# Two-layer trunk with gated, attention and state-space mixers and feed-forward

A Trainium2 kernel in Tile, and a series of changes to it. Each change is traced through the code, then its result is given.

For each of two layers the kernel runs `mixers` (a gated spatial branch, attention and a state-space branch) and then `mlp`, both adding into the resident activations `x`. Weights are streamed by `sp.dma_start` into `raw` tiles and split by `split` into F32R high and low parts, so that each block is the sum of three matmul products in PSUM. `entry` starts the first blocks of a stage on the unnormalised activations prepared by `Early`; `settle` later multiplies by the norm factor and adds the shift, while `modulated` builds the normalised chunks `h` for the remaining blocks. PSUM is divided into three `acc`, three `mx`, one `yi` and one `yy` bank, and short-lived rows go through four `ck` slots. Ordering comes from tile dependencies: a tile takes its slot at its first write and gives it back after its last access.

## The inputs

The reference program's inputs, by name, type and shape:

~~~text
x_prompt: float32 [1, 256, 1024]
x_sample: float32 [8, 16, 1024]
c_prompt: float32 [1, 1024]
c_sample: float32 [8, 1024]
cache_attn_k: float32 [2, 8, 128, 2, 64]
cache_attn_v: float32 [2, 8, 128, 2, 64]
state_ssm: float32 [2, 8, 16, 64, 128]
state_conv: float32 [2, 8, 3, 1536]
w_ada: float32 [2, 1024, 6144]
b_ada: float32 [2, 6144]
g_mix: float32 [2, 1024]
w_in: float32 [2, 1024, 7440]
sinks: float32 [2, 8]
conv_w: float32 [2, 4, 1536]
conv_b: float32 [2, 1536]
dt_bias: float32 [2, 16]
a_log: float32 [2, 16]
d_skip: float32 [2, 16]
ssm_norm_w: float32 [2, 1024]
gm_ln_g: float32 [2, 512]
gm_ln_b: float32 [2, 512]
gm_w_s: float32 [2, 4, 128, 128]
gm_b_s: float32 [2, 4, 128]
w_attn_o: float32 [2, 512, 1024]
w_ssm_o: float32 [2, 1024, 1024]
w_gm_o: float32 [2, 512, 1024]
w_out: float32 [2, 1024, 1024]
g_ff: float32 [2, 1024]
w_ff1: float32 [2, 1024, 4096]
w_ff2: float32 [2, 4096, 1024]
g_final: float32 [1024]
~~~

## The kernel

This version passes the check below. Parts that the changes do not touch are left out, as marked.

~~~python
import math
from contextlib import ExitStack
import numpy as np
import concourse.bass as bass
import concourse.tile as tile
from concourse import mybir
from concourse._compat import with_exitstack
F32 = mybir.dt.float32
F32R = mybir.dt.float32r
AF = mybir.ActivationFunctionType
ALU = mybir.AluOpType
AX = mybir.AxisListType
L = 2
D = 1024
T = 384
NC = 10
TM = T + NC
NP = 256
KD = 8
U = 1024
UKV = 544
EPS = 1e-6
GC = math.sqrt(2.0 / math.pi)
NEG = -1e30
AHEAD = 1000
SPARE = [[12 + 6 * n for n in range(12)] + [83 + a * n for n in range(b)] for a, b in ((5, 12), (7, 4))]
def _layout(*fields):
    at, out = 0, {}
    for name, width in fields:
        out[name] = (at, width)
        at += width
    return out, at
SM, SMW = _layout(
# ... lines 34 to 36 left out
CN, CNW = _layout(
# ... lines 38 to 40 left out
GM, GMW = _layout(("ln_g", 512), ("ln_b", 512), ("bs", 512), ("wp", 512), ("ws", 512))
GROUPS, NU = _layout(
    ("gu", 4), ("gv", 4), ("q", 4), ("xbc", 12), ("gm", 12), ("attn", 12), ("z", 8), ("ssm", 16), ("out", 8), ("ff1", 32), ("ff2", 32),
)
XBC = [0, 1, 2, 3, 8, 10, 4, 5, 6, 7, 9, 11]
ADA = [(k, 8 + k) for k in range(8)] + [(k, k + 1) for k in range(16, 24, 2)] + [(24 + k, 32 + k) for k in range(8)] + [(k, k + 1) for k in range(40, 48, 2)]
@with_exitstack
def trunk_kernel(ctx, tc, x_in, c_in, w_ada, sm_in, gf_in, cn_in, wst, wkv, gmc, kc_in, vc_in, hs_in, cs_in,
# ... lines 49 to 51 left out
    cpool = ctx.enter_context(tc.tile_pool(name="cpool", bufs=1))
    wpool = ctx.enter_context(tc.tile_pool(name="wpool", bufs=1))
    pspool = ctx.enter_context(tc.tile_pool(name="pspool", bufs=1, space=bass.MemoryType.PSUM))
    ids = [0]
    def nm(s):
        ids[0] += 1
        return f"{s}{ids[0]}"
    def psum(tag, bufs):
        return pspool.tile([128, 512], F32, tag=tag, name=nm(tag), bufs=bufs)
    def acc():
        return psum("acc", 3)
    def mx():
        return psum("mx", 3)
    def yi():
        return psum("yi", 1)
    def yy():
        return psum("yy", 1)
    def mm(out, lhsT, rhs, start, stop):
        pe.matmul(out, lhsT, rhs, start=start, stop=stop, skip_group_check=True)
    def one(shape, name):
        return cpool.tile(list(shape), F32, name=name)
# ... lines 73 to 78 left out
    s1r = cpool.tile([128, 128], F32R, name="s1r")
# ... lines 80 to 91 left out
    def const(name):
        o, w = CN[name]
        return cn[:, o:o + w]
    ident, t1, t1s, s1, s1s, sel = (const(n) for n in ("ident", "t1", "t1s", "s1", "s1s", "sel"))
    cos, sin = (const(n).rearrange("p (i d) -> p i d", i=3) for n in ("cos", "sin"))
    def small(l, name):
        o, w = SM[name]
        return sm[:, l, o:o + w]
    def transpose(out, in_):
        pe.transpose(out, in_, ident)
    def raw_tile():
        return wpool.tile([128, U], F32, tag="raw", name=nm("raw"), bufs=4)
    def hot():
        return tc.high_priority(offset=AHEAD)
    def split(raw, n, place=None, bufs=4):
        hi = (place or wpool).tile([128, U], F32R, tag="whi", name=nm("whi"), bufs=bufs)
        lo = (place or wpool).tile([128, U], F32R, tag="wlo", name=nm("wlo"), bufs=bufs)
        with hot():
            act.copy(hi[:, :n], raw[:, :n])
            dve.tensor_tensor(lo[:, :n], raw[:, :n], hi[:, :n].bitcast(F32), ALU.subtract)
        return hi[:, :n], lo[:, :n]
    class Stream:
        def __init__(self, l):
            self.l, self.at, self.n, self.ready, self.part = l, {}, 0, [], iter(())
        def unit(self, group, *place):
            if self.ready:
                return self.ready.pop(0)
            n = self.at.get(group, 0)
            self.at[group] = n + 1
            self.n += 1
            if self.n in SPARE[self.l]:
                self.part = ada(*flow[self.l].pop(0))
            next(self.part, None)
            r = raw_tile()
            sp.dma_start(out=r[:, :U], in_=wst[self.l, GROUPS[group][0] + n])
            return split(r, U, *place)
        def fetch(self, group):
            self.ready.append(self.unit(group))
    def f_block(out, w, acts, k0, nk, nk_all):
        whi, wlo = w
        for k in range(nk):
            a, b = whi[:, k * 128:(k + 1) * 128], wlo[:, k * 128:(k + 1) * 128]
            hi, lo = acts[k0 + k]
            mm(out, a, hi, k0 + k == 0, False)
            mm(out, a, lo, False, False)
            mm(out, b, hi, False, k0 + k == nk_all - 1)
    def f_blocks(outs, ws, acts):
        for k in range(KD):
            f_chunk(outs, ws, acts, k)
    def f_chunk(outs, ws, acts, k):
        c = slice(k * 128, (k + 1) * 128)
        hi, lo = acts[k]
        for out, (whi, wlo) in zip(outs, ws):
            mm(out, whi[:, c], hi, k == 0, False)
            mm(out, wlo[:, c], hi, False, False)
        for out, (whi, wlo) in zip(outs, ws):
            mm(out, whi[:, c], lo, False, k == KD - 1)
    def t_group(outs, units, n, kper, acts):
        k = 0
        for whi, wlo in units:
            for kk in range(kper):
                a, b = whi[:, kk * n:(kk + 1) * n], wlo[:, kk * n:(kk + 1) * n]
                hi, lo = acts[k]
                for i in range(3):
                    c = slice(i * 128, (i + 1) * 128)
                    mm(outs[i][:, :n], hi[:, c], a, k == 0, False)
                    mm(outs[i][:, :n], lo[:, c], a, False, False)
                    mm(outs[i][:, :n], hi[:, c], b, False, k == KD - 1)
                k += 1
    def bc(ap, shape, axis):
        return ap.unsqueeze(axis).to_broadcast(list(shape))
    def bt(ap):
        return bc(ap, (128, 8, 16), 2)
    def smp(ap):
        return ap.rearrange("p (b t) -> p b t", b=8)
    def to_hl(hi, lo, t):
        act.copy(hi, t)
        dve.tensor_tensor(lo, t, hi.bitcast(F32), ALU.subtract)
    mod = {}
    def ada(l, a, b, raws=raw_tile, bank=acc):
        if l not in mod:
            mod[l] = cpool.tile([128, 48, NC], F32, tag="mod", name=nm("mod"), bufs=2)
# ... lines 174 to 178 left out
        for u in range(2):
            for k in range(4):
                mm(p[32 * k:32 * k + 32, 0:256], sc[:, 4 * u + k, :], w[u][:, k * 256:(k + 1) * 256], u == 0, u == 1)
        s = ck()[:, 0:256]
        dve.tensor_copy(s, p[:, 0:256])
        yield
        for j in range(2):
            transpose(p[:, 256 + j * 128:384 + j * 128], s[:, j * 128:(j + 1) * 128])
        t = wpool.tile([128, 2, NC], F32, tag="adar", name=nm("adar"), bufs=2)
        dve.tensor_reduce(t, p[:, 256:512].rearrange("p (c k n) -> p c n k", c=2, k=4)[:, :, 0:NC], AX.X, ALU.add)
        two = slice(a, b + 1, b - a)
        dve.tensor_tensor(mod[l][:, two, :], t, bc(small(l, "b_ada")[:, two], (128, 2, NC), 2), ALU.add)
    def finish(step):
        for _ in step:
            pass
    flow = [[(0, *p) for p in ADA[8:]] + [(1, *p) for p in ADA[:8]], [(1, *p) for p in ADA[8:]]]
    def ck():
        return wpool.tile([128, T], F32, tag="ck", name=nm("ck"), bufs=4)
    class Norm:
        def __init__(self):
            self.n, self.parts = 0, []
        def add(self, ap, last_tanh=True):
            t = wpool.tile([128, T], F32, tag="sqa", name=nm("sqa"), bufs=1) if self.n == 0 else ck()
            if self.n < KD - 1:
                act.activation(t, ap, AF.Square)
            else:
                act.activation(t[:, :NP], ap[:, :NP], AF.Square)
                pool.tensor_tensor(t[:, NP:], ap[:, NP:], ap[:, NP:], ALU.mult)
            self.n += 1
            if self.n == 6 and last_tanh:
                act.activation(wpool.tile([128, 1], F32, tag="root", name=nm("root"), bufs=1), t[:, 0:1], AF.Sqrt)
            if 1 < self.n < KD:
                dve.tensor_tensor(self.parts[0], self.parts[0], t, ALU.add)
            else:
                self.parts.append(t)
        def rstd(self, eps):
            p = mx()
            v, r = p[:, 400:403], p[:, :T]
            for j, a in enumerate(self.parts):
                for i in range(3):
                    mm(v[:, i:i + 1], a[:, i * 128:(i + 1) * 128], ones[:, 0:1], j + i == 0, j + i == 3)
            d = wpool.tile([128, 3], F32, tag="sd", name=nm("sd"), bufs=2)
            act.activation(d, v, AF.Sqrt, bias=eps, scale=1.0 / D)
            dve.reciprocal(d, d)
            g = ck()
            for i in range(3):
                c = slice(i * 128, (i + 1) * 128)
                if i == 1:
                    act.mul(g[:, c], ident, d[:, i:i + 1])
                else:
                    dve.tensor_scalar(g[:, c], ident, d[:, i:i + 1], None, ALU.mult)
                mm(r[:, c], ones, g[:, c], True, True)
            return r
    def hchunks(width=T):
        return [
            (wpool.tile([128, TM], F32R, tag="hhi", name=nm("hhi"), bufs=KD)[:, :width],
             wpool.tile([128, TM], F32R, tag="hlo", name=nm("hlo"), bufs=KD)[:, :width])
            for _ in range(KD)
        ]
    def modulated(l, k, rstd, which, gname, out, place):
        hi, lo = out
        c = which * 24 + k
        shift, scale = mod[l][:, c, :], mod[l][:, c + 8, :]
        a = wpool.tile([128, NC], F32, tag="amod", name=nm("amod"), bufs=4)
        dve.tensor_scalar(a, scale, 1.0, small(l, gname)[:, k:k + 1], ALU.add, ALU.mult)
        t = place()[:, :T]
        dve.tensor_tensor(t, x[:, k, :], rstd, ALU.mult)
        s = smp(t[:, NP:])
        pool.tensor_tensor(s, s, bt(a[:, 1:9]), ALU.mult)
        pool.tensor_tensor(s, s, bt(shift[:, 1:9]), ALU.add)
        act.activation(hi[:, :NP], t[:, :NP], AF.Identity, bias=shift[:, 0:1], scale=a[:, 0:1])
        dve.tensor_scalar(t[:, :NP], t[:, :NP], a[:, 0:1], shift[:, 0:1], ALU.mult, ALU.add)
        act.copy(hi[:, NP:], t[:, NP:])
        dve.tensor_tensor(lo, t, hi.bitcast(F32), ALU.subtract)
    class Early:
        def __init__(self, l, which, gname, acts):
            self.l, self.which, self.gname, self.acts = l, which, gname, acts
        def add(self, k):
            hi, lo = self.acts[k]
            c = self.which * 24 + k
            a = wpool.tile([128, NC], F32, tag="amod", name=nm("amod"), bufs=4)
            dve.tensor_scalar(a, mod[self.l][:, c + 8, :], 1.0, small(self.l, self.gname)[:, k:k + 1], ALU.add, ALU.mult)
            s = wpool.tile([128, 128 + NC], F32, tag="rs", name=nm("rs"), bufs=2)
            pool.tensor_tensor(smp(s[:, 0:128]), smp(x[:, k, NP:]), bt(a[:, 1:9]), ALU.mult)
            pool.tensor_copy(s[:, 128:], mod[self.l][:, c, :])
            act.activation(hi[:, :NP], x[:, k, :NP], AF.Identity, scale=a[:, 0:1])
            act.copy(hi[:, NP:], s)
            dve.scalar_tensor_tensor(lo[:, :NP], x[:, k, :NP], a[:, 0:1], hi[:, :NP].bitcast(F32), ALU.mult, ALU.subtract)
            pool.tensor_tensor(lo[:, NP:], s, hi[:, NP:].bitcast(F32), ALU.subtract)
    def settle(p, rstd):
        t = ck()
        s = wpool.tile([128, NC], F32, tag="adat", name=nm("adat"), bufs=2)
        with hot():
            act.copy(s, p[:, T:TM])
            dve.tensor_tensor(t, p[:, :T], rstd, ALU.mult)
            dve.tensor_scalar(t[:, :NP], t[:, :NP], s[:, 0:1], None, ALU.add)
            pool.tensor_tensor(smp(t[:, NP:]), smp(t[:, NP:]), bt(s[:, 1:9]), ALU.add)
        return t
    def entry(l, norm, which, early, place, group):
        ps = [yi(), yy(), mx(), mx()]
        outs = [p[:, :TM] for p in ps]
        f_blocks(outs[:2], [streams[l].unit(group) for _ in range(2)], early.acts)
        with tc.high_priority(offset=2 * AHEAD):
            rstd = norm.rstd(eps1)
        rs = wpool.tile([128, T], F32, tag="sqa", name=nm("sqa"), bufs=1)
        act.copy(rs, rstd)
        h = hchunks()
        def full(k):
            with tc.high_priority(offset=2 * AHEAD):
                modulated(l, k, rstd, which, early.gname, h[k], place)
        apart = which == 1
        if apart:
            for k in range(KD):
                full(k)
        ws = [streams[l].unit(group) for _ in range(2)]
        for k in range(KD):
            f_chunk(outs[2:], ws, early.acts, k)
            if not apart:
                full(k)
        return h, (settle(p, rs) for p in ps)
    def residual(p, k, g):
        t = wpool.tile([128, 128 + NC], F32, tag="rs", name=nm("rs"), bufs=2)[:, 0:128]
        dve.tensor_tensor(smp(t), smp(p[:, NP:T]), bt(g[:, k, 1:9]), ALU.mult)
        dve.scalar_tensor_tensor(x[:, k, :NP], p[:, :NP], g[:, k, 0:1], x[:, k, :NP], ALU.mult, ALU.add)
        dve.tensor_tensor(x[:, k, NP:], x[:, k, NP:], t, ALU.add)
    th = ck()[:, 0:256].rearrange("p (k n) -> p k n", k=KD)
    act.activation(th, sc, AF.Tanh, scale=0.5)
    dve.scalar_tensor_tensor(sc, th, 1.0, sc, ALU.add, ALU.mult)
    dve.tensor_scalar(sc, sc, 0.5, None, ALU.mult)
    streams = [Stream(l) for l in range(L)]
    with tc.tile_pool(name="start", bufs=1) as start:
        def early():
            return start.tile([128, U], F32, tag="early", name=nm("early"), bufs=14)
        norm = Norm()
        for k in range(KD):
            norm.add(x[:, k, :])
        finish(ada(0, 0, 8, early, mx))
        rstd = norm.rstd(eps1)
        h0, first, ws = hchunks(), [acc(), acc(), acc(), yy()], []
        for k in range(KD):
            if k:
                finish(ada(0, k, 8 + k, early, mx))
            modulated(0, k, rstd, 0, "g_mix", h0[k], lambda: start.tile([128, T], F32, tag="h", name=nm("h"), bufs=6))
            if k > 1 and k < 6:
                ws.append(streams[0].unit("gu", start, 4))
            if k == 5:
                for j in range(k):
                    f_chunk([p[:, :T] for p in first], ws, h0, j)
            if k > 4:
                f_chunk([p[:, :T] for p in first], ws, h0, k)
    sp.dma_start(out=gfin, in_=gf_in)
    dve.tensor_copy(s1r, s1)
    def mixers(l, pa, st, h, first):
        def tm(dt=F32):
            return pa.tile([128, 512], dt, tag="tm", name=nm("tm"), bufs=14)
        def quad(dt=F32, width=T):
            return pa.tile([128, 4, TM], dt, tag="quad", name=nm("quad"), bufs=4)[:, :, :width]
        def wide(shape):
            return pa.tile([128, *shape], F32, tag="wide", name=nm("wide"), bufs=3)
        def tiny(shape):
            return pa.tile([128, *shape], F32, tag="tiny", name=nm("tiny"), bufs=8)
        def single(shape, name, dt=F32):
            return pa.tile([128, *shape], dt, tag=name, name=nm(name), bufs=1)
        cols = [slice(i * 128, (i + 1) * 128) for i in range(3)]
        def gelu2(out, p, n):
            a = tm()[:, :n]
            with hot():
                act.activation(a, p, AF.Square)
                dve.tensor_scalar(a, a, GC * 0.044715, GC, ALU.mult, ALU.add)
                dve.tensor_tensor(a, a, p, ALU.mult)
                act.activation(a, a, AF.Tanh)
                dve.scalar_tensor_tensor(out, a, 1.0, p, ALU.add, ALU.mult)
        u = quad()
        for c, p in enumerate(first):
            gelu2(u[:, c], p[:, :T], T)
        outs = [mx() for _ in range(3)]
        t_group(outs, [st.unit("gv") for _ in range(4)], 512, 2, h)
        gml = [tm() for _ in range(5)]
        for n, t in enumerate(gml):
            sp.dma_start(out=t, in_=gmc[l, :, n * 512:(n + 1) * 512])
        lg, lb, gbs, wp, ws = gml
        for w, mk in ((wp, t1), (ws, t1s)):
            wv = w.rearrange("p (g t) -> p g t", g=4)
            pool.tensor_tensor(wv, wv, bc(mk, (128, 4, 128), 1), ALU.mult)
        vg = []
        for i in range(3):
            v = tm()
            gelu2(v, outs[i], 512)
            st6 = tiny((6,))
            mv = tiny((2,))
            dve.bn_stats(st6, v)
            dve.bn_aggr(mv, st6)
            vg.append((v, mv))
        for v, mv in vg:
            act.activation(mv[:, 1:2], mv[:, 1:2], AF.Sqrt, bias=eps4)
            dve.reciprocal(mv[:, 1:2], mv[:, 1:2])
            dve.tensor_scalar(v, v, mv[:, 0:1], mv[:, 1:2], ALU.subtract, ALU.mult)
            pool.tensor_tensor(v, v, lg, ALU.mult)
            pool.tensor_tensor(v, v, lb, ALU.add)
        sp.dma_start(out=gv_out[l], in_=vg[2][0])
        outs = [acc() for _ in range(3)]
        units = []
        for n in range(4):
            r = raw_tile()
            sp.dma_start(out=r[:, :UKV], in_=wkv[l, n])
            units.append(split(r, UKV))
        t_group(outs, units, 272, 2, h)
        kv = single((3, 272), "kv")
        for i in range(3):
            with hot():
                act.copy(kv[:, i, :], outs[i][:, :272])
        dt, dta = single((3, 16), "dt"), single((3, 16), "dta")
        nega, raw, e, z, z2 = tiny((16,)), tiny((3, 16)), tiny((3, 16)), tiny((3, 16)), tiny((3, 16))
        act.activation(nega, small(l, "a_log"), AF.Exp)
        dve.tensor_tensor(raw, kv[:, :, 256:272], bc(small(l, "dt_bias"), (128, 3, 16), 1), ALU.add)
        dve.scalar_tensor_tensor(e, raw, -1.0, raw, ALU.mult, ALU.min)
        act.activation(e, e, AF.Exp)
# ... lines 396 to 406 left out
        dtr = single((2, 3, 16), "dtr", F32R)
        to_hl(dtr[:, 0], dtr[:, 1], dta)
        dsel = single((144,), "dsel")
        dve.tensor_tensor(
            dsel[:, 0:128].rearrange("p (b h) -> p b h", b=8), bc(dta[:, 2], (128, 8, 16), 1), bc(sel, (128, 8, 16), 2), ALU.mult)
        dve.tensor_copy(dsel[:, 128:144], dta[:, 1])
        outs = [mx() for _ in range(3)]
        t_group(outs, [st.unit("q") for _ in range(4)], 512, 2, h)
        qs = [tm() for _ in range(3)]
        for i in range(3):
            with hot():
                act.mul(qs[i], outs[i], 0.125)
        def rope(src, heads, i):
            v = src.rearrange("p (h d) -> p h d", d=64)
            x1, x2 = v[:, :, 0:8], v[:, :, 8:16]
            c, s = bc(cos[:, i], (128, heads, 8), 1), bc(sin[:, i], (128, heads, 8), 1)
            t = [pa.tile([128, 8, 8], F32, tag="rt", name=nm("rt"), bufs=4) for _ in range(4)]
            for dst, a, b in zip(t, (x1, x2, x2, x1), (c, s, c, s)):
                pool.tensor_tensor(dst[:, :heads], a, b, ALU.mult)
            pool.tensor_tensor(x1, t[0][:, :heads], t[1][:, :heads], ALU.subtract)
            pool.tensor_tensor(x2, t[2][:, :heads], t[3][:, :heads], ALU.add)
        for i in range(3):
# ... lines 429 to 439 left out
        def sums():
            p = mx()
            two = dta[:, 0:2].rearrange("p i h -> p (i h)")
            for o, w, r in ((0, t1, two), (32, t1s, dta[:, 2]), (48, s1, two), (80, s1s, dta[:, 2]), (96, ones, dsel)):
                mm(p[:, o:o + r.shape[1]], w, r, True, True)
            act.activation(ex, p[:, 0:240], AF.Exp)
        qT = wide((4, NP))
        qTs = tm().rearrange("p (b g q) -> p b g q", b=8, g=4)
        kT = single((T,), "kT")
        def turn_k():
            p = mx()
            for i in range(3):
                transpose(p[:, cols[i]], kv[:, i, 0:128])
            act.copy(kT, p[:, :T])
        def turn_q(i):
            p = mx()
            for g in range(4):
                transpose(p[:, g * 128:(g + 1) * 128], qs[i][:, g * 128:(g + 1) * 128])
            if i < 2:
                act.copy(qT[:, :, cols[i]], p.rearrange("p (g t) -> p g t", g=4))
            else:
                act.copy(qTs.rearrange("p b g q -> p g b q"), p.rearrange("p (g b q) -> p g b q", g=4, b=8))
        ghi, glo = quad(F32R), quad(F32R)
        gm = [(ghi[:, g], glo[:, g]) for g in range(4)]
        def mix(i):
            gb = gbs.rearrange("p (g t) -> p g t", g=4)
            w = ws if i == 2 else wp
            p = mx()
            for g in range(4):
                c = slice(g * 128, (g + 1) * 128)
                mm(p[:, c], vg[i][0][:, c], w[:, c], True, True)
            t = tm()
            tv = t.rearrange("p (g t) -> p g t", g=4)
            if i < 2:
                dve.tensor_tensor(t, p, gbs, ALU.add)
            else:
                dve.tensor_tensor(
                    t.rearrange("p (g b q) -> p g b q", g=4, b=8), p.rearrange("p (g b q) -> p g b q", g=4, b=8),
                    bc(gb[:, :, 0:16], (128, 4, 8, 16), 2), ALU.add)
            dve.scalar_tensor_tensor(tv, u[:, :, cols[i]], 0.5, tv, ALU.mult, ALU.mult)
            to_hl(ghi[:, :, cols[i]], glo[:, :, cols[i]], tv)
        ahi, alo = quad(F32R), quad(F32R)
        def softmax_rows(pt, n, sink, e):
            m, den, es = tiny((4,)), tiny((4,)), tiny((4,))
            dve.tensor_reduce(m[:, :n], pt, AX.X, ALU.max)
            dve.tensor_tensor(m[:, :n], m[:, :n], sink, ALU.max)
            dve.tensor_scalar(m[:, :n], m[:, :n], -1.0, None, ALU.mult)
            dve.tensor_tensor(es[:, :n], m[:, :n], sink, ALU.add)
            act.activation(es[:, :n], es[:, :n], AF.Exp)
            for g in range(n):
                act.activation(e[:, g], pt[:, g], AF.Exp, bias=m[:, g:g + 1], accum_out=den[:, g:g + 1])
            dve.tensor_tensor(den[:, :n], den[:, :n], es[:, :n], ALU.add)
            dve.reciprocal(den[:, :n], den[:, :n])
            return den[:, :n]
        def scores(i, g0, ng, nk):
            pk = [mx().rearrange("p (g k) -> p g k", g=ng) for _ in range(2)]
            for kh in range(2):
                r = slice(64 * kh, 64 * kh + 64)
# ... lines 498 to 509 left out
        def turn_p(i, ng, es, kh):
            pts = []
            for kt in range(i + 1):
                p = mx()
                for g in range(ng):
                    transpose(p[:, g * 128:(g + 1) * 128], es[kh][:, g, kt * 128:(kt + 1) * 128])
                pt = tm()
                act.copy(pt[:, :ng * 128], p[:, :ng * 128])
                pts.append(pt)
            return pts
        def values(i, ng, po, kh, pts):
            for kt, pt in enumerate(pts):
                mm(po[64 * kh:64 * kh + 64, :ng * 128], kv[:, kt, 128 + 64 * kh:192 + 64 * kh], pt[:, :ng * 128],
                   kt == 0, kt == i)
        def attended(i, g0, ng, po):
            pv = po[:, :ng * 128].rearrange("p (g t) -> p g t", g=ng)
            act.copy(ahi[:, g0:g0 + ng, cols[i]], pv)
            dve.tensor_tensor(alo[:, g0:g0 + ng, cols[i]], pv, ahi[:, g0:g0 + ng, cols[i]].bitcast(F32), ALU.subtract)
# ... lines 528 to 584 left out
        def conv(c):
# ... lines 586 to 603 left out
            q = pa.tile([128, T], F32, tag="xs" if c < 8 else "bc", name=nm("xs"), bufs=8 if c < 8 else 4)
# ... lines 605 to 608 left out
        def heads(ap):
            return ap.rearrange("p (h d) -> p h d", h=8)
        def hb_(ap):
            return bc(ap, (128, 8, 64), 2)
        def ssd(g):
# ... lines 614 to 633 left out
            def scaled(i):
                p = mx()
                for c in range(4):
                    transpose(p[:, c * 128:(c + 1) * 128], xs[4 * g + c][:, cols[i]])
                a, b = tm(), tm()
                dve.tensor_tensor(heads(a), heads(p), hb_(dt[:, i, hs]), ALU.mult)
                pool.tensor_tensor(heads(b), heads(a), hb_(erest[i][:, hs]), ALU.mult)
                xdt.append(a)
                xde.append(b)
# ... lines 643 to 659 left out
            dve.tensor_tensor(heads(yin[1]), heads(p), hb_(ecum[1][:, hs]), ALU.mult)
            xr = [tm(F32R) for _ in range(2)]
            to_hl(xr[0], xr[1], xde[2])
            def decay(hq, i):
                h0 = 8 * g + 4 * hq
                rs = [tm(F32R).rearrange("p (h t) -> p h t", h=4) for _ in range(2)]
                for j, e in enumerate((pool, dve)):
                    e.tensor_tensor(
                        rs[j], bc(t1, (128, 4, 128), 1), bc(dtr[:, j, i, h0:h0 + 4].bitcast(F32), (128, 4, 128), 2), ALU.mult)
                return rs
            def mask(hq, i, rs):
                p = mx()
                for j in range(2):
                    mm(p, s1r, rs[j].rearrange("p h t -> p (h t)"), j == 0, j == 1)
                m = tm().rearrange("p (h t) -> p h t", h=4)
                act.activation(m, p.rearrange("p (h t) -> p h t", h=4), AF.Exp)
                dve.tensor_tensor(m, m, bc(cbm[:, i], (128, 4, 128), 1), ALU.mult)
                return m
            def within(hq, i, m):
                p = yy()
                yb = [p[:, c * 128:(c + 1) * 128] for c in range(2)]
                for c in range(2):
# ... lines 682 to 688 left out
                for c in range(2):
                    k = 4 * g + 2 * hq + c
                    y = xs[k][:, cols[i]]
                    dve.scalar_tensor_tensor(y, y, small(l, "dskip")[:, k:k + 1], yb[c], ALU.mult, ALU.add)
            py = yi()
            def sample(n, b, hb):
                r = slice(32 * (b // 2), 32 * (b // 2) + 32)
                hn = tm()
                mm(py[r, :], cpad[:, b % 2, r], hb, n < 4, n >= 4)
                bm = pa.tile([128, 2, 128], F32R, tag="bm", name=nm("bm"), bufs=2)
                dve.tensor_scalar(bm, btr.bitcast(F32), sel[:, b:b + 1], None, ALU.mult)
                p = mx()
                mm(p, bm[:, 0], xr[0], True, False)
                mm(p, bm[:, 0], xr[1], False, False)
# ... lines 703 to 706 left out
            def state(b):
                hb = tm()
                sp.dma_start(out=hb, in_=hs_in[l, :, b, half])
                return hb
            todo = [(0, 0), (1, 0), (0, 1), (1, 1), (0, 2), (1, 2)]
            order = (0, 2, 4, 6, 1, 3, 5, 7)
            hb, rs, m = state(order[0]), decay(*todo[0]), None
            yield
            for n, b in enumerate(order):
                if n < 7:
                    nxt = state(order[n + 1])
                if m is not None:
                    within(*todo[n - 1], m)
                    m = None
                if n < 4:
                    m = mask(*todo[n], rs)
                    if n < 3:
                        rs = decay(*todo[n + 1])
                sample(n, b, hb)
                hb = nxt
                yield
            yin[2] = tm()
            dve.tensor_tensor(heads(yin[2]), heads(py), hb_(ecum[2][:, hs]), ALU.mult)
            ms = [mask(*a, decay(*a)) for a in todo[4:]]
# ... lines 731 to 733 left out
        def chores():
# ... lines 735 to 749 left out
            yield
            po = yi()
            for kh in range(2):
                values(0, 4, po, kh, pts[kh])
            attended(0, 0, 4, po)
            for g0 in (0, 2):
                es = scores(1, g0, 2, 256)
                yield
                po = yi()
                pts = turn_p(1, 2, es, 0)
                yield
# ... lines 761 to 769 left out
        def side():
            next(work, None)
        for c in XBC:
            conv(c)
        sp.dma_start(out=co_out[l], in_=cout)
        mgt = [wide((3, T)) for _ in range(3)]
        mg = [mgt[k // 3][:, k % 3] for k in range(KD)]
        def gate(group):
            side()
            p = acc()
            f_block(p[:, :T], st.unit(group), h, 0, KD, KD)
            t = ck()
            with hot():
                act.activation(t, p[:, :T], AF.Tanh, scale=0.5)
            return t
        def half_branch(group, acts, first):
            for n in range(0, KD, 2):
                gs = [gate(group), gate(group)]
                side()
                whi, wlo = st.unit(group)
                for j in range(2):
                    p = acc()
                    f_block(p[:, :T], (whi[:, j * 512:(j + 1) * 512], wlo[:, j * 512:(j + 1) * 512]), acts, 0, 4, 4)
                    o = mg[n + j] if first else gs[j]
                    with hot():
                        dve.scalar_tensor_tensor(o, gs[j], 1.0, p[:, :T], ALU.add, ALU.mult)
                    if not first:
                        pool.tensor_tensor(mg[n + j], mg[n + j], o, ALU.add)
        half_branch("gm", gm, True)
        half_branch("attn", attn, False)
        sq = Norm()
        sh, sl = [quad(F32R), quad(F32R)], [quad(F32R), quad(F32R)]
        ssm = [(sh[c // 4][:, c % 4], sl[c // 4][:, c % 4]) for c in range(KD)]
        for c in range(KD):
            side()
            p = acc()
            f_block(p[:, :T], st.unit("z"), h, 0, KD, KD)
            t = ck()
            with hot():
                act.activation(t, p[:, :T], AF.Tanh, scale=0.5)
                dve.scalar_tensor_tensor(t, t, 1.0, p[:, :T], ALU.add, ALU.mult)
            if c == 4:
                for _ in work:
                    pass
            dve.tensor_tensor(xs[c], xs[c], t, ALU.mult)
            sq.add(xs[c], False)
            w = small(l, "ssm_w")[:, c:c + 1]
            act.mul(ssm[c][0], xs[c], w)
            dve.scalar_tensor_tensor(ssm[c][1], xs[c], w, ssm[c][0].bitcast(F32), ALU.mult, ALU.subtract)
        rs = tm()[:, :T]
        act.copy(rs, sq.rstd(eps4))
        gs = [gate("ssm") for _ in range(2)]
        m2 = hchunks()
        for n in range(KD):
            g = gs.pop(0)
            p = acc()
            f_block(p[:, :T], st.unit("ssm"), ssm, 0, KD, KD)
            if n < KD - 2:
                gs.append(gate("ssm"))
            with hot():
                dve.scalar_tensor_tensor(g, g, 1.0, p[:, :T], ALU.add, ALU.mult)
            pool.tensor_tensor(g, g, rs, ALU.mult)
            dve.tensor_tensor(mg[n], mg[n], g, ALU.add)
            to_hl(m2[n][0], m2[n][1], mg[n])
        gh = cpool.tile([128, KD, NC], F32, tag="gh", name=nm("gh"), bufs=1)
        dve.tensor_scalar(gh, mod[l][:, 16:24, :], 0.5, None, ALU.mult)
        norm = Norm()
        xh, xl = [[quad(F32R, TM) for _ in range(2)] for _ in range(2)]
        early = Early(l, 1, "g_ff", [(xh[k // 4][:, k % 4], xl[k // 4][:, k % 4]) for k in range(KD)])
        for n in range(KD):
            p = acc()
            f_block(p[:, :T], st.unit("out"), m2, 0, KD, KD)
            residual(p, n, gh)
            norm.add(x[:, n, :])
            early.add(n)
        return norm, early
    def mlp(l, pb, st, h, first):
        f = []
        ps = [acc() for _ in range(2)]
        f_blocks([p[:, :T] for p in ps], [st.unit("ff1") for _ in ps], h)
        for n in range(32):
            if n < 6:
                p = next(first) if n < 4 else ps[n - 4]
            else:
                p = acc()
                f_block(p[:, :T], st.unit("ff1"), h, 0, KD, KD)
            t = ck()
            act.activation(t, p[:, :T], AF.Relu)
            dve.tensor_tensor(t, t, t, ALU.mult)
            hi = pb.tile([128, T], F32R, tag="fhi", name=nm("fhi"), bufs=32)
            lo = pb.tile([128, T], F32R, tag="flo", name=nm("flo"), bufs=32)
            to_hl(hi, lo, t)
            f.append((hi, lo))
        norm = Norm()
        early = Early(1, 0, "g_mix", hchunks(TM)) if not l else None
        for n in range(KD):
            p = acc()
            for q in range(4):
                f_block(p[:, :T], st.unit("ff2"), f, q * 8, 8, 32)
            residual(p, n, mod[l][:, 40:48, :])
            norm.add(x[:, n, :])
            if not l:
                early.add(n)
        return norm, early
    for l in range(L):
        with tc.tile_pool(name=f"pa{l}", bufs=1, reuse_waits="tile") as pa:
            if l:
                h0, first = entry(l, norm, 0, early, lambda: pa.tile([128, 512], F32, tag="tm", name=nm("tm"), bufs=14), "gu")
            norm, early = mixers(l, pa, streams[l], h0, first)
        with tc.tile_pool(name=f"pb{l}", bufs=1, reuse_waits="tile") as pb:
            h, first = entry(l, norm, 1, early, ck, "ff1")
            norm, early = mlp(l, pb, streams[l], h, first)
    rstd = norm.rstd(eps1)
    for k in range(KD):
        dve.scalar_tensor_tensor(x[:, k, :], x[:, k, :], gfin[:, k:k + 1], rstd, ALU.mult, ALU.mult)
        sp.dma_start(out=y_out[:, k, :], in_=x[:, k, :])
def _blocks(w):
    l, k, n = w.shape
    return w.reshape(l, k // 128, 128, n // 128, 128).transpose(0, 3, 2, 1, 4).reshape(l, n // 128, 128, k)
def _rows(w, per):
    l, k, n = w.shape
    return w.reshape(l, k // 128 // per, per, 128, n).transpose(0, 1, 3, 2, 4).reshape(l, k // 128 // per, 128, per * n)
def _pairs(w):
    b = _blocks(w)
    l, n, p, k = b.shape
    return b.reshape(l, n // 2, 2, p, k).transpose(0, 1, 3, 2, 4).reshape(l, n // 2, p, 2 * k)
def _host(i):
# ... lines 897 to 906 left out
    def cols(v):
        return v.reshape(L, -1, 128).transpose(0, 2, 1)
    def rep(v):
        return np.broadcast_to(v[:, None, :], (L, 128, v.shape[-1]))
    sinks = ins["sinks"]
    srow = np.arange(128) % 64 // 16
    s = {
        "b_ada": cols(ins["b_ada"]), "g_mix": cols(ins["g_mix"]), "g_ff": cols(ins["g_ff"]), "ssm_w": cols(ins["ssm_norm_w"]),
        "conv_w": ins["conv_w"].reshape(L, 4, 12, 128).transpose(0, 3, 2, 1).reshape(L, 128, 48),
        "conv_b": cols(ins["conv_b"]), "dskip": cols(np.repeat(ins["d_skip"], 64, axis=1)),
# ... lines 917 to 940 left out
    def half(g, b):
        out = []
        for n in range(4):
            out += [g[:, 2 * n], g[:, 2 * n + 1], b[:, n]]
        return np.stack(out, axis=1)
# ... lines 946 to 948 left out
    g = {
        "gu": _blocks(w[:, :, 3344:3856]), "gv": _rows(w[:, :, 3856:4368], 2), "q": _rows(q, 2), "xbc": xbc,
        "gm": half(gates[:, 16:24], go), "attn": half(gates[:, 0:8], ao), "z": _blocks(w[:, :, 768:1792]), "ssm": ss,
        "out": _blocks(ins["w_out"]), "ff1": _blocks(ins["w_ff1"]), "ff2": ff2,
    }
# ... lines 954 to 966 left out
_INS = ["x", "c", "w_ada", "sm", "gf", "cn", "wst", "wkv", "gmc", "kc", "vc", "hs", "cs"]
_OUTS = [
# ... lines 969 to 971 left out
def kernel(**inputs):
# ... lines 973 to 977 left out
    for name in _INS:
        a = np.ascontiguousarray(host[name])
        arrays[f"in_{name}_dram"] = a
        args.append(nc.dram_tensor(f"in_{name}_dram", a.shape, F32, kind="ExternalInput").ap())
    for name, shape in _OUTS:
        args.append(nc.dram_tensor(f"out_{name}_dram", shape, F32, kind="ExternalOutput").ap())
# ... lines 984 to 999 left out
~~~

## The check

Each version is built for the chip and then run in the instruction-level simulator with its race detector on. The run must end, and the outputs must be finite and agree with the reference within bounds. A version can fail by a data race (a PSUM bank conflict among them), a semaphore race, a deadlock, NaN or inf, wrong values, a read of memory that it has not written, or a refusal by the build. The simulator fills memory that was never written with NaN and refuses most reads of bytes that still belong to an earlier tile. Tile gives a tile its slot at its first write; tiles of one tag take their slots in the order in which the code first writes them, while other ready work may be reordered; a deadlock over slots is found when the kernel is built.

## Change 1, to the kernel above

~~~diff
--- before.py
+++ after.py
@@ -280,22 +280,15 @@
         f_blocks(outs[:2], [streams[l].unit(group) for _ in range(2)], early.acts)
         with tc.high_priority(offset=2 * AHEAD):
             rstd = norm.rstd(eps1)
-        rs = wpool.tile([128, T], F32, tag="sqa", name=nm("sqa"), bufs=1)
+        for out in outs[2:]:
+            f_block(out, streams[l].unit(group), early.acts, 0, KD, KD)
+        rs = ck()
         act.copy(rs, rstd)
         h = hchunks()
-        def full(k):
+        for k in range(KD):
             with tc.high_priority(offset=2 * AHEAD):
                 modulated(l, k, rstd, which, early.gname, h[k], place)
-        apart = which == 1
-        if apart:
-            for k in range(KD):
-                full(k)
-        ws = [streams[l].unit(group) for _ in range(2)]
-        for k in range(KD):
-            f_chunk(outs[2:], ws, early.acts, k)
-            if not apart:
-                full(k)
-        return h, (settle(p, rs) for p in ps)
+        return h, [settle(p, rs) for p in ps]
     def residual(p, k, g):
         t = wpool.tile([128, 128 + NC], F32, tag="rs", name=nm("rs"), bufs=2)[:, 0:128]
         dve.tensor_tensor(smp(t), smp(p[:, NP:T]), bt(g[:, k, 1:9]), ALU.mult)
@@ -349,7 +342,9 @@
                 act.activation(a, a, AF.Tanh)
                 dve.scalar_tensor_tensor(out, a, 1.0, p, ALU.add, ALU.mult)
         u = quad()
-        for c, p in enumerate(first):
+        ps = [acc() for _ in range(4 - len(first))]
+        f_blocks([p[:, :T] for p in ps], [st.unit("gu") for _ in ps], h)
+        for c, p in enumerate(first + ps):
             gelu2(u[:, c], p[:, :T], T)
         outs = [mx() for _ in range(3)]
         t_group(outs, [st.unit("gv") for _ in range(4)], 512, 2, h)
@@ -847,9 +842,10 @@
         f = []
         ps = [acc() for _ in range(2)]
         f_blocks([p[:, :T] for p in ps], [st.unit("ff1") for _ in ps], h)
+        ps = first + ps
         for n in range(32):
             if n < 6:
-                p = next(first) if n < 4 else ps[n - 4]
+                p = ps[n]
             else:
                 p = acc()
                 f_block(p[:, :T], st.unit("ff1"), h, 0, KD, KD)
~~~

The change makes `entry` compute its third and fourth blocks with `f_block` before the eight `modulated` calls, keeps `rs` in a `ck` tile, and returns the `settle` results as a list. Two things are to be checked: whether the `mx` banks cover `norm.rstd` and both blocks of `outs[2:]`, and whether the four `ck` slots can serve `rs`, four `settle` tiles and the later `Relu` tiles in order.

The `mx` tag has `bufs=3`. The matmuls of `norm.rstd` first write one bank, the two `f_block` calls then write `outs[2]` and `outs[3]`, and `entry` writes no further `mx` tile before `settle` reads these. Three tiles meet three banks, so this place holds.

The `ck` tag has `bufs=4`. `rs = ck()` takes one slot and is read by `dve.tensor_tensor(t, p[:, :T], rstd, ALU.mult)` in every `settle`. In the feed-forward entry of layer 0 the eight `modulated` tiles also come from `ck`, but each is free once its `lo` is written. The list then runs all four `settle` calls before `entry` returns, and the first three of their tiles bring the held slots to 1 + 3 = 4.

The fourth `t` needs a slot. `rs` is kept by that very multiplication. The other three are kept for `act.activation(t, p[:, :T], AF.Relu)` at `n` of 0, 1 and 2, and each `Relu` writes a new `ck` tile, which stands behind the fourth `t` and finds no free slot. The circle is closed and nothing is released.

Verdict: it deadlocks.

Result: the version deadlocked.

~~~text
DeadlockException: Deadlock detected!
Tile ck1032_5179 (needed by I-5182, InstTensorTensor from kernel.py::273) is waiting for a slot of tag 'ck' of pool 'wpool' (bufs=4); all of that tag's slots are held by ck1026_5161, ck1028_5167, ck1030_5173, ck993_5063.
Tile acc1068_5332 (needed by I-5343, InstMatmult from kernel.py::70) is waiting for a slot of tag 'acc' of pool 'pspool' (bufs=3); all of that tag's slots are held by acc1034_5185, acc1035_5186, acc1061_5294.
Tile whi1103_5507 (needed by I-5509, InstTensorCopy from kernel.py::110) is waiting for a slot of tag 'whi' of pool 'wpool' (bufs=4); all of that tag's slots are held by whi1072_5339, whi1081_5388, whi1089_5431, whi1096_5469.
[cut]
~~~

## Change 2, to the kernel above

~~~diff
--- before.py
+++ after.py
@@ -275,27 +275,17 @@
             pool.tensor_tensor(smp(t[:, NP:]), smp(t[:, NP:]), bt(s[:, 1:9]), ALU.add)
         return t
     def entry(l, norm, which, early, place, group):
-        ps = [yi(), yy(), mx(), mx()]
-        outs = [p[:, :TM] for p in ps]
-        f_blocks(outs[:2], [streams[l].unit(group) for _ in range(2)], early.acts)
+        ws, ps = [streams[l].unit(group) for _ in range(2)], [mx() for _ in range(2)]
+        f_blocks([p[:, :TM] for p in ps], ws, early.acts)
         with tc.high_priority(offset=2 * AHEAD):
             rstd = norm.rstd(eps1)
-        rs = wpool.tile([128, T], F32, tag="sqa", name=nm("sqa"), bufs=1)
+        rs = ck()
         act.copy(rs, rstd)
         h = hchunks()
-        def full(k):
+        for k in range(KD):
             with tc.high_priority(offset=2 * AHEAD):
                 modulated(l, k, rstd, which, early.gname, h[k], place)
-        apart = which == 1
-        if apart:
-            for k in range(KD):
-                full(k)
-        ws = [streams[l].unit(group) for _ in range(2)]
-        for k in range(KD):
-            f_chunk(outs[2:], ws, early.acts, k)
-            if not apart:
-                full(k)
-        return h, (settle(p, rs) for p in ps)
+        return h, [settle(p, rs) for p in ps]
     def residual(p, k, g):
         t = wpool.tile([128, 128 + NC], F32, tag="rs", name=nm("rs"), bufs=2)[:, 0:128]
         dve.tensor_tensor(smp(t), smp(p[:, NP:T]), bt(g[:, k, 1:9]), ALU.mult)
@@ -847,9 +837,10 @@
         f = []
         ps = [acc() for _ in range(2)]
         f_blocks([p[:, :T] for p in ps], [st.unit("ff1") for _ in ps], h)
+        ps = first + ps
         for n in range(32):
-            if n < 6:
-                p = next(first) if n < 4 else ps[n - 4]
+            if n < 4:
+                p = ps[n]
             else:
                 p = acc()
                 f_block(p[:, :T], st.unit("ff1"), h, 0, KD, KD)
~~~

The change makes `entry` compute two early blocks instead of four, keeps `rs` in a `ck` tile, returns a list, and has `mlp` take four prepared blocks. Two things are to be checked: whether the four `ck` slots suffice for `rs`, the `settle` tiles and the `Relu` tiles in `mlp`, and whether all four columns of `u` in `mixers` are written in both layers.

`ck` has four slots. `rs` takes one and the two `settle` tiles take two more; the second `settle` is the last reader of `rs`, and it waits for nothing that `mlp` does. The `Relu` at `n` of 0 therefore finds a slot and then frees the first `settle` tile. `first + ps` holds 2 + 2 blocks for `n < 4`, so the first place holds.

In layer 0 `first` is `[acc(), acc(), acc(), yy()]`, and `for c, p in enumerate(first):` writes all four columns of `u`. In layer 1 `first` comes from `entry`, whose `ps`, from `[mx() for _ in range(2)]`, gives two entries. `gelu2` writes only `u[:, 0]` and `u[:, 1]`, and two of the four `gu` units are never fetched.

`mix` reads `u[:, :, cols[i]]`, all four columns. `pa1` is opened after `pb0` has closed, so columns 2 and 3 lie on bytes last written as `fhi` or `flo` tiles of layer 0. The simulator refuses that read; a chip would multiply stale feed-forward data into the gated branch.

Verdict: it reads memory that it has not written, or goes out of bounds.

Result: the version read memory that it had not written, or went out of bounds.

~~~text
RuntimeError: Attempt to read data for sbuf tensor quad1496_7797 (id: 1250) accessed memory that's potentially conflicting with
  - fhi1095_5488 (line 850, id: 891)
  - fhi1102_5526 (line 850, id: 897)
  - fhi1111_5568 (line 850, id: 905)
~~~

## Change 3, to the kernel above

~~~diff
--- before.py
+++ after.py
@@ -275,27 +275,17 @@
             pool.tensor_tensor(smp(t[:, NP:]), smp(t[:, NP:]), bt(s[:, 1:9]), ALU.add)
         return t
     def entry(l, norm, which, early, place, group):
-        ps = [yi(), yy(), mx(), mx()]
-        outs = [p[:, :TM] for p in ps]
-        f_blocks(outs[:2], [streams[l].unit(group) for _ in range(2)], early.acts)
+        ws, ps = [streams[l].unit(group) for _ in range(2)], [mx() for _ in range(2)]
+        f_blocks([p[:, :TM] for p in ps], ws, early.acts)
         with tc.high_priority(offset=2 * AHEAD):
             rstd = norm.rstd(eps1)
-        rs = wpool.tile([128, T], F32, tag="sqa", name=nm("sqa"), bufs=1)
+        rs = ck()
         act.copy(rs, rstd)
         h = hchunks()
-        def full(k):
+        for k in range(KD):
             with tc.high_priority(offset=2 * AHEAD):
                 modulated(l, k, rstd, which, early.gname, h[k], place)
-        apart = which == 1
-        if apart:
-            for k in range(KD):
-                full(k)
-        ws = [streams[l].unit(group) for _ in range(2)]
-        for k in range(KD):
-            f_chunk(outs[2:], ws, early.acts, k)
-            if not apart:
-                full(k)
-        return h, (settle(p, rs) for p in ps)
+        return h, [settle(p, rs) for p in ps]
     def residual(p, k, g):
         t = wpool.tile([128, 128 + NC], F32, tag="rs", name=nm("rs"), bufs=2)[:, 0:128]
         dve.tensor_tensor(smp(t), smp(p[:, NP:T]), bt(g[:, k, 1:9]), ALU.mult)
@@ -798,8 +788,6 @@
         half_branch("gm", gm, True)
         half_branch("attn", attn, False)
         sq = Norm()
-        sh, sl = [quad(F32R), quad(F32R)], [quad(F32R), quad(F32R)]
-        ssm = [(sh[c // 4][:, c % 4], sl[c // 4][:, c % 4]) for c in range(KD)]
         for c in range(KD):
             side()
             p = acc()
@@ -813,12 +801,15 @@
                     pass
             dve.tensor_tensor(xs[c], xs[c], t, ALU.mult)
             sq.add(xs[c], False)
-            w = small(l, "ssm_w")[:, c:c + 1]
-            act.mul(ssm[c][0], xs[c], w)
-            dve.scalar_tensor_tensor(ssm[c][1], xs[c], w, ssm[c][0].bitcast(F32), ALU.mult, ALU.subtract)
-        rs = tm()[:, :T]
-        act.copy(rs, sq.rstd(eps4))
+        rstd = sq.rstd(eps4)
         gs = [gate("ssm") for _ in range(2)]
+        sh, sl = [quad(F32R), quad(F32R)], [quad(F32R), quad(F32R)]
+        ssm = []
+        for c in range(KD):
+            dve.scalar_tensor_tensor(xs[c], xs[c], small(l, "ssm_w")[:, c:c + 1], rstd, ALU.mult, ALU.mult)
+            hi, lo = sh[c // 4][:, c % 4], sl[c // 4][:, c % 4]
+            to_hl(hi, lo, xs[c])
+            ssm.append((hi, lo))
         m2 = hchunks()
         for n in range(KD):
             g = gs.pop(0)
@@ -828,7 +819,6 @@
                 gs.append(gate("ssm"))
             with hot():
                 dve.scalar_tensor_tensor(g, g, 1.0, p[:, :T], ALU.add, ALU.mult)
-            pool.tensor_tensor(g, g, rs, ALU.mult)
             dve.tensor_tensor(mg[n], mg[n], g, ALU.add)
             to_hl(m2[n][0], m2[n][1], mg[n])
         gh = cpool.tile([128, KD, NC], F32, tag="gh", name=nm("gh"), bufs=1)
@@ -847,9 +837,10 @@
         f = []
         ps = [acc() for _ in range(2)]
         f_blocks([p[:, :T] for p in ps], [st.unit("ff1") for _ in ps], h)
+        ps = first + ps
         for n in range(32):
-            if n < 6:
-                p = next(first) if n < 4 else ps[n - 4]
+            if n < 4:
+                p = ps[n]
             else:
                 p = acc()
                 f_block(p[:, :T], st.unit("ff1"), h, 0, KD, KD)
~~~

The change cuts `entry` to two early blocks returned as a list, and applies `ssm_w` and `rstd` to `xs` before the `ssm` matmuls instead of scaling `g` by `rs` afterwards. Two things are to be checked: whether every column of `u` that `mixers` reads is written in each layer, and whether the `mx` bank holding `rstd` stays intact until the last `xs[c]` is scaled.

`mixers` fills `u` by `for c, p in enumerate(first):`. In layer 0 `first` holds four banks, three `acc` and one `yy`, so four columns are written. In layer 1 `first` is the list from `entry`, built over `ps`, which is `[mx() for _ in range(2)]`: two entries, hence only `u[:, 0]` and `u[:, 1]`. `mix` then reads `u[:, :, cols[i]]`, four columns. `pa1` reuses the space of the closed `pb0`, whose only tiles are `fhi` and `flo`, so columns 2 and 3 still belong to those earlier tiles. The read is refused, and on a chip it would bring in stale data.

`rstd = sq.rstd(eps4)` stays in an `mx` bank. The two `gate("ssm")` calls write `acc` banks, and their `side()` does nothing because `work` was drained at `c == 4`. The bank is released after the eighth scaling of `xs[c]`, where it is the only PSUM input, as the Trainium skill's page "PSUM — Partial Sum Buffer" requires of VectorE. A factor per token commutes with the sum over channels, so this place holds; the unwritten columns break the version.

Verdict: it reads memory that it has not written, or goes out of bounds.

Result: the version read memory that it had not written, or went out of bounds.

~~~text
RuntimeError: Attempt to read data for sbuf tensor quad1495_7795 (id: 1249) accessed memory that's potentially conflicting with
  - fhi1094_5486 (line 850, id: 890)
  - fhi1101_5524 (line 850, id: 896)
  - fhi1110_5566 (line 850, id: 904)
~~~

## Change 4, to the kernel above

~~~diff
--- before.py
+++ after.py
@@ -275,27 +275,17 @@
             pool.tensor_tensor(smp(t[:, NP:]), smp(t[:, NP:]), bt(s[:, 1:9]), ALU.add)
         return t
     def entry(l, norm, which, early, place, group):
-        ps = [yi(), yy(), mx(), mx()]
-        outs = [p[:, :TM] for p in ps]
-        f_blocks(outs[:2], [streams[l].unit(group) for _ in range(2)], early.acts)
+        ws, ps = [streams[l].unit(group) for _ in range(2)], [mx() for _ in range(2)]
+        f_blocks([p[:, :TM] for p in ps], ws, early.acts)
         with tc.high_priority(offset=2 * AHEAD):
             rstd = norm.rstd(eps1)
-        rs = wpool.tile([128, T], F32, tag="sqa", name=nm("sqa"), bufs=1)
+        rs = ck()
         act.copy(rs, rstd)
         h = hchunks()
-        def full(k):
+        for k in range(KD):
             with tc.high_priority(offset=2 * AHEAD):
                 modulated(l, k, rstd, which, early.gname, h[k], place)
-        apart = which == 1
-        if apart:
-            for k in range(KD):
-                full(k)
-        ws = [streams[l].unit(group) for _ in range(2)]
-        for k in range(KD):
-            f_chunk(outs[2:], ws, early.acts, k)
-            if not apart:
-                full(k)
-        return h, (settle(p, rs) for p in ps)
+        return h, [settle(p, rs) for p in ps]
     def residual(p, k, g):
         t = wpool.tile([128, 128 + NC], F32, tag="rs", name=nm("rs"), bufs=2)[:, 0:128]
         dve.tensor_tensor(smp(t), smp(p[:, NP:T]), bt(g[:, k, 1:9]), ALU.mult)
@@ -349,7 +339,9 @@
                 act.activation(a, a, AF.Tanh)
                 dve.scalar_tensor_tensor(out, a, 1.0, p, ALU.add, ALU.mult)
         u = quad()
-        for c, p in enumerate(first):
+        ps = [acc() for _ in range(4 - len(first))]
+        f_blocks([p[:, :T] for p in ps], [st.unit("gu") for _ in ps], h)
+        for c, p in enumerate(first + ps):
             gelu2(u[:, c], p[:, :T], T)
         outs = [mx() for _ in range(3)]
         t_group(outs, [st.unit("gv") for _ in range(4)], 512, 2, h)
@@ -847,9 +839,10 @@
         f = []
         ps = [acc() for _ in range(2)]
         f_blocks([p[:, :T] for p in ps], [st.unit("ff1") for _ in ps], h)
+        ps = first + ps
         for n in range(32):
-            if n < 6:
-                p = next(first) if n < 4 else ps[n - 4]
+            if n < 4:
+                p = ps[n]
             else:
                 p = acc()
                 f_block(p[:, :T], st.unit("ff1"), h, 0, KD, KD)
~~~

The change cuts `entry` to two early blocks returned as a list, with `mixers` computing any missing `gu` blocks from `h` and `mlp` taking four prepared blocks. Two things are to be checked: whether `first + ps` gives `gelu2` four blocks in weight order in both layers, and whether the four `ck` slots can serve `rs`, the `settle` tiles and the `Relu` tiles without a circular wait.

The `gu` group has four units. In layer 0 `first` already has four entries, so `4 - len(first)` is 0 and `f_blocks` receives empty lists. In layer 1 `entry` fetches units 0 and 1 and `mixers` fetches units 2 and 3 into two `acc` banks, computed from the normalised `h`. `first + ps` is four blocks in unit order both times, and `gelu2` writes `u[:, 0]` to `u[:, 3]` before `mix` reads them. In `mlp` the units 0 and 1, then 2 and 3, serve `n < 4`, and unit 4 follows at `n` of 4.

`ck` has four slots. `rs` and two `settle` tiles take three; the `ada` step in progress can keep one more as `s` across its `yield`. The `modulated` tiles precede the `settle` tiles and are each freed after `lo`. The second `settle` is the last reader of `rs` and needs no later tile, so its slot comes back for the `Relu` at `n` of 0, which frees the first `settle` tile for the next. In layer 1's `mixers`, `gelu2` writes `tm` tiles and asks for no `ck` slot. No wait for a `ck` slot is circular, and the two early blocks with the bank of `rstd` fit the three `mx` banks.

Verdict: it passes the check.

Result: the version passed the check.

## Change 5, to the kernel above

~~~diff
--- before.py
+++ after.py
@@ -828,7 +828,6 @@
                 gs.append(gate("ssm"))
             with hot():
                 dve.scalar_tensor_tensor(g, g, 1.0, p[:, :T], ALU.add, ALU.mult)
-            pool.tensor_tensor(g, g, rs, ALU.mult)
             dve.tensor_tensor(mg[n], mg[n], g, ALU.add)
             to_hl(m2[n][0], m2[n][1], mg[n])
         gh = cpool.tile([128, KD, NC], F32, tag="gh", name=nm("gh"), bufs=1)
~~~

The change removes the multiplication of `g` by `rs` in the `ssm` loop of `mixers`, leaving the code that computes `rs` in place. Two things are to be checked: whether the factor from `sq.rstd(eps4)` still reaches the `ssm` term added to `mg[n]`, and whether the `tm` tile of `rs`, now written without a reader, is still released for later tiles.

`sq.rstd(eps4)` returns, for each token column, one over the root mean square of the gated `xs`. Its only consumer is `act.copy(rs, sq.rstd(eps4))`, and the only reader of `rs` was the deleted `pool.tensor_tensor(g, g, rs, ALU.mult)`. The operands of the matmul do not carry the factor either: `act.mul(ssm[c][0], xs[c], w)` and the line after it apply `ssm_w` alone. So `mg[n]` receives the `ssm` term without its normalisation.

Nothing in the code keeps the missing factor near one. `t` is built as `(tanh + 1) * p`, twice the SiLU of `z`, and only the division by the root mean square removed that 2 together with the scale of `xs`. Since `mg[n]` already holds the two other branches, a later norm cannot undo the wrong weight. It passes through `m2` and `residual` into `x`, and from layer 0 into everything that layer 1 computes from `x`.

The `tm` tile of `rs` has one access left, the copy, and is released after it; the copy also reads and frees the `mx` bank. Slots are sound, and the values are wrong.

Verdict: it gives wrong values.

Result: the version gave wrong values.

~~~text
output 0 (1, 256, 1024): relative error 8.243e-01 (under 2e-2 is asked for); farthest at (0, 116, 262): 3.6234686374664307 for -3.7701938152313232
output 1 (8, 16, 1024): relative error 8.222e-01 (under 2e-2 is asked for); farthest at (3, 14, 812): 3.9663660526275635 for -2.706864833831787
output 2 (2, 1, 128, 2, 64): relative error 4.677e-01 (under 2e-2 is asked for); farthest at (1, 0, 26, 1, 16): -0.5535663366317749 for 2.246039628982544
output 3 (2, 1, 128, 2, 64): relative error 4.622e-01 (under 2e-2 is asked for); farthest at (1, 0, 123, 1, 46): 3.3212502002716064 for 0.5716292858123779
output 4 (2, 1, 16, 64, 128): relative error 6.120e-01 (under 2e-2 is asked for); farthest at (1, 0, 12, 34, 113): 0.28234151005744934 for 1.5773935317993164
[cut]
~~~
